# A change to a kernel

A Trainium2 kernel in raw Bass. Each change is traced through the code before it is run; then its result is given, and at the end why.

## The inputs

From the reference program:

~~~python
D_MODEL = 1024
BATCH = 1
SEQ = 1024
DEPTH = 1
DEC_BATCH = 8
DEC_SEQ = 1
PAST_LEN = 8192
PAGE_SIZE = 128
EPS = 1e-6
Q_BLOCK = 128
MLA_HEADS = 8
MLA_NOPE = 64
MLA_ROPE = 32
MLA_V = 64
Q_LORA = 256
KV_LORA = 128
ROPE_BASE = 10000.0
MLA_SCALE = (MLA_NOPE + MLA_ROPE) ** -0.5
DSA_HEADS = 8
DSA_HEAD_DIM = 64
DSA_SCALE = DSA_HEAD_DIM ** -0.5
IDX_HEADS = 8
IDX_DIM = 64
IDX_TOPK_MAX = 256
REL_BUCKETS = 32
REL_MAX_DIST = 128
N_EXPERTS = 64
TOP_K = 6
N_GROUPS = 8
TOPK_GROUPS = 4
D_EXPERT = 256
D_SHARED = 256
ROUTED_SCALE = 2.5
EXPERT_BLOCK = 128
MLA_OUT = MLA_HEADS * MLA_V
DSA_OUT = DSA_HEADS * DSA_HEAD_DIM
MIX_WIDTH = MLA_OUT + DSA_OUT
IN_SIZES = (Q_LORA, KV_LORA, MLA_ROPE, DSA_OUT, DSA_OUT, DSA_OUT, IDX_HEADS * IDX_DIM, IDX_DIM, IDX_HEADS)
D_IN = Q_LORA + KV_LORA + MLA_ROPE + 3 * DSA_OUT + IDX_HEADS * IDX_DIM + IDX_DIM + IDX_HEADS
kernel_name = 'hymba_mla_dsa_moe_adaln_step'
~~~

The reference program's inputs, by name, type and shape:

~~~text
x_prompt: float32 [1, 1024, 1024]
x_sample: float32 [8, 1, 1024]
cache_mla_latent: float32 [1, 640, 128, 128]
cache_mla_krope: float32 [1, 640, 128, 32]
cache_dsa_k: float32 [1, 640, 128, 8, 64]
cache_dsa_v: float32 [1, 640, 128, 8, 64]
cache_idx_k: float32 [1, 640, 128, 64]
page_table: int32 [8, 64]
c_prompt: float32 [1, 1024]
c_sample: float32 [8, 1024]
rel_bias: float32 [32, 8]
w_ada: float32 [1, 1024, 6144]
b_ada: float32 [1, 6144]
g_attn_norm: float32 [1, 1024]
w_in: float32 [1, 1024, 2536]
g_q_lora: float32 [1, 256]
w_q_up: float32 [1, 256, 768]
g_kv_lora: float32 [1, 128]
w_kv_up: float32 [1, 128, 1024]
g_mla_qn: float32 [1, 64]
g_mla_qr: float32 [1, 32]
g_mla_kn: float32 [1, 64]
g_mla_kr: float32 [1, 32]
g_dsa_q: float32 [1, 64]
g_dsa_k: float32 [1, 64]
w_out: float32 [1, 1024, 1024]
g_ffn_norm: float32 [1, 1024]
w_router: float32 [1, 1024, 64]
b_router: float32 [1, 64]
w_e_gu: float32 [1, 64, 1024, 512]
w_e_down: float32 [1, 64, 256, 1024]
w_s_gu: float32 [1, 1024, 512]
w_s_down: float32 [1, 256, 1024]
~~~

## The kernel

This version passes the check below. Parts that the changes do not touch are left out, as marked.

~~~python
import math
from contextlib import ExitStack
import numpy as np
import concourse.bass as bass
from concourse import mybir
F32 = mybir.dt.float32
I32 = mybir.dt.int32
U32 = mybir.dt.uint32
BF16 = mybir.dt.bfloat16
ALU = mybir.AluOpType
ACT = mybir.ActivationFunctionType
AX = mybir.AxisListType
RMAX = bass.bass_isa.ReduceOp.max
P = 128
D = 1024
KD = D // P
SEQ, NS, PAST, PAGE = 1024, 8, 8192, 128
NT = SEQ // P
NTOK = SEQ + NS
# ... lines 20 to 24 left out
MLA_SCALE = QK ** -0.5
DSA_SCALE = 64 ** -0.5
TOPK = 256
NB_REL = 32
NE, TK, NG, TKG, DE = 64, 6, 8, 4, 256
# ... lines 30 to 33 left out
NEG = -3.0e38
NC9 = NS + 1
GRP = 64
NQ = -(-(NE + (NTOK * TK - NE) // GRP) // 4)
NQ += NQ % 2
# ... lines 39 to 44 stand in the diff
        return max(d, 0)
    return min(exact + int(math.log(d / exact) / math.log(128 / exact) * (NB_REL - exact) + 1e-9), NB_REL - 1)
def shape_constants():
# ... lines 48 to 100 left out
    at, cols, n = {}, [], 0
    for k, v in c.items():
        at[k] = (n, v.shape[1])
# ... lines 104 to 115 left out
def build(nc, T):
    root = ExitStack()
    with root:
        sem_cache = {}
        def sem(name):
            if name not in sem_cache:
                sem_cache[name] = nc.alloc_semaphore(name)
            return sem_cache[name]
        stage_name = [""]
        def alloc(ctx):
            def sb(name, shape, dt=F32):
                return ctx.enter_context(nc.sbuf_tensor(stage_name[0] + name, shape, dt))
            def ps(name, dt=F32):
                return ctx.enter_context(nc.psum_tensor(stage_name[0] + name, [P, 512], dt))
            return sb, ps
        sb, _ = alloc(root)
        K = sb("K", [P, CONST.shape[1]])
        G = {"K": K, "c": lambda k: K[:, CONST_AT[k][0]:CONST_AT[k][0] + CONST_AT[k][1]]}
# ... lines 134 to 141 stand in the diff
        G["list"] = sb("list", [P, NBLK + 2], I32)
        G["pages"] = sb("pages", [P, NS // 2], I32)
# ... lines 144 to 147 left out
        for st in (stage_ada, stage_in, stage_prompt, stage_out, stage_dispatch, stage_routed,
                   stage_combine):
            stage_name[0] = st.__name__[6:] + "_"
            if st is stage_ada:
                weights_in = root.enter_context(ExitStack())
                G["Win"] = alloc(weights_in)[0]("Win", [P, KD, D_IN])
                G["x0"], G["s_x0"] = alloc(weights_in)[0]("x0", [P, D]), nc.alloc_semaphore("x_first")
# ... lines 155 to 160 stand in the diff
            if st is stage_out:
                G["z"] = sb("z", [P, NT + 1, D])
# ... lines 163 to 172 left out
            nc.clear_and_free_semaphores(list(sem_cache.values()))
# ... lines 174 to 177 left out
    def link(ins):
        n[0] += 1
        ins.then_inc(s, 1)
        eng.wait_ge(s, n[0])
    return link
def stage_ada(nc, T, G, sem, sb, ps):
# ... lines 184 to 187 left out
    W = [sb(f"Wada{i}", [P, 2048]) for i in range(KD)]
    mod = sb("mod", [P, 512])
# ... lines 190 to 194 left out
    s_k, s_c, s_w, s_b = sem("ada_const"), sem("ada_c"), [sem(f"ada_w{i}") for i in range(KD)], sem("ada_b")
    s_sc, s_cT, s_cTs, s_mm, s_mod, s_z = (sem("ada_" + n) for n in ("silu", "cT", "cTs", "mm", "mod", "z"))
    s_tr, s_gt, s_v = sem("ada_tr"), sem("ada_gt"), sem("ada_v")
    with nc.Block() as block:
        @block.sync
        def _(sp):
            sp.dma_start(K[:, :], T["const"]).then_inc(s_k, 16)
            sp.dma_start(cs[0:NS, :], T["c_sample"]).then_inc(s_c, 16)
            sp.dma_start(cs[NS:NC9, :], T["c_prompt"]).then_inc(s_c, 16)
            sp.dma_start(gr[:, :], T["g_attn_norm"][0].rearrange("(k p) -> k p", p=P)).then_inc(s_c, 16)
            for k in range(KD):
                sp.dma_start(W[k][:, :], T["w_ada"][0, k * P:(k + 1) * P, 0:2048]).then_inc(s_w[k], 16)
                if k == 0:
                    sp.wait_ge(s_z, 1)
                    for j in range(4):
                        sp.dma_start(badd[32 * j:32 * j + NC9, :], T["b_ada"][:, 512 * j:512 * j + 512].to_broadcast([NC9, 512])).then_inc(s_b, 16)
            sp.dma_start(G["x0"][:, :], T["x_prompt"][0, 0:P, :]).then_inc(G["s_x0"], 16)
        @block.scalar
        def _(act):
            act.wait_ge(s_c, 48)
            act.activation(sc[:, :], cs[:, :], ACT.Sigmoid).then_inc(s_sc, 1)
            act.wait_ge(s_w[KD - 2], 16)
            for (a, b), s in zip(in_cols(), G["s_win"]):
                act.dma_start(G["Win"][:, :, a:b], T["w_in"][0, :, a:b].rearrange("(k p) n -> p k n", p=P)).then_inc(s, 16)
        @block.tensor
        def _(pe):
            pe.wait_ge(s_k, 16)
            pe.wait_ge(s_sc, 2)
            for k in range(KD):
                m = pe.transpose(pt[:, k * NC9:(k + 1) * NC9], sc[:, k * P:(k + 1) * P], c("ident")[0:NC9, 0:NC9])
            m.then_inc(s_cT, 1)
            pe.transpose(pg[:, 0:KD], gr[:, :], c("ident")[0:KD, 0:KD]).then_inc(s_gt, 1)
            pe.wait_ge(s_cTs, 1)
            pe.wait_ge(s_z, 1)
            for k in range(KD):
                pe.wait_ge(s_w[k], 16)
                for j in range(4):
                    m = pe.matmul(pm[32 * j:32 * j + NC9, :], cT[:, k, :], W[k][:, 512 * j:512 * j + 512], start=(k == 0), stop=(k == KD - 1))
            m.then_inc(s_mm, 1)
            pe.wait_ge(s_mod, 1)
            for z in range(4):
                m = pe.transpose(pb[:, z * P:(z + 1) * P], mod[:, z * P:(z + 1) * P], c("ident"))
            m.then_inc(s_tr, 1)
        @block.vector
        def _(dve):
            link = serial(dve, s_v)
            link(dve.memset(badd[:, :], 0.0))
            link(dve.memset(pm[:, :], 0.0))
            dve.sem_inc(s_z, 1)
            dve.wait_ge(s_sc, 1)
            dve.tensor_tensor(sc[:, :], sc[:, :], cs[:, :], ALU.mult).then_inc(s_sc, 1)
            link(dve.memset(one[:, :], 1.0))
            dve.wait_ge(s_cT, 1)
            dve.tensor_copy(cT[:, :, :].rearrange("p k n -> p (k n)"), pt[:, 0:KD * NC9]).then_inc(s_cTs, 1)
            dve.wait_ge(s_gt, 1)
            link(dve.tensor_copy(gT[:, :], pg[:, 0:KD]))
            dve.wait_ge(s_b, 16 * 4)
            dve.wait_ge(s_mm, 1)
            dve.tensor_tensor(mod[:, :], pm[:, :], badd[:, :], ALU.add).then_inc(s_mod, 1)
            half = lambda j: pb[:, :].rearrange("p (z j r) -> p j z r", z=4, j=4)[:, j:j + 2, :, 0:NC9]
            rows = lambda t: t.rearrange("p (j z) r -> p j z r", j=2)
            dve.wait_ge(s_tr, 1)
            link(dve.tensor_copy(rows(G["Ba"][:, :, :]), half(0)))
            link(dve.tensor_tensor(rows(G["Aa"][:, :, :]), half(2), one[:, :].rearrange("p (j z r) -> p j z r", j=2, z=4), ALU.add))
            link(dve.tensor_tensor(G["Aa"][:, :, :], G["Aa"][:, :, :], gT[:, :].unsqueeze(2).to_broadcast([P, KD, NC9]), ALU.mult))
def tiles():
    return [(t, P if t < NT else NS) for t in range(NT + 1)]
def token_rows(prompt, sample, t):
    return prompt[t * P:(t + 1) * P, :] if t < NT else sample
def stage_in(nc, T, G, sem, sb, ps):
    c = G["c"]
    NTT = NT + 1
# ... lines 267 to 294 left out
    s_ss, s_rs, s_xn, s_t, s_h, s_p, s_e, s_eps, s_b, s_w2, s_v = (
        sem("in_" + n) for n in ("ss", "rstd", "xn", "t", "h", "p", "evac", "eps", "b", "weights", "v"))
    s_x, s_wc, s_cs = sem("in_x"), G["s_win"], [sem("in_cs0"), sem("in_cs1")]
    s_o, s_qT, s_ckT, s_q, s_root, s_rooted, s_rows, s_tT, s_te, s_rd, s_vc = (
# ... lines 299 to 570 left out
            def link(ins):
                go(ins)
                dve.wait_ge(s_v, done[0])
# ... lines 574 to 666 left out
def stage_prompt(nc, T, G, sem, sb, ps):
    FIRST = TOPK // P
    widths = [(i + 1) * P for i in range(NT)]
    at = [sum(widths[FIRST:i]) for i in range(NT)]
    U = sb("U", [P, sum(widths[FIRST:])])
    thr = sb("thrU", [P, NT - FIRST], I32)
    ctxw, sbw, _ = scoped(nc)
    with ctxw:
        W = sbw("W", [P, U.shape[1]], I32)
# ... lines 676 to 686 left out
def all_scores(nc, T, G, sem, sb, ps, U, W, FIRST, widths, at):
    c, pages, pagef, SD = G["c"], G["pages"], G["pagef"], G["SD"]
    NSEL = NT - FIRST
    NPAIR = NSEL * H // 2
    NP2, NQ, NKI = NS // 2, 4, 8
    NG = NP2 * NQ
# ... lines 693 to 712 left out
    pT, pS, pZ = [ps("dT0"), ps("dT1")], ps("dS"), ps("dZ")
    pU = [[ps(f"iS{i}{a}") for a in range(2)] for i in range(2)]
    s_k, s_k7, s_wi, s_q, s_s, s_r, s_a, s_v, s_rel, s_bd, s_bv, s_bo, s_bt = (
        sem("ix_" + n) for n in ("k", "k7", "wi", "q", "s", "relu", "acc", "v", "rel", "biasd", "biasv", "biaso", "biast"))
    s_pg, s_dq, s_idx, s_qt, s_qb, s_T, s_evd, s_eva, s_S, s_R, s_z, s_wx, s_wc, s_ws, s_sd = (
        sem("di_" + n) for n in ("pg", "q", "idx", "qt", "qb", "T", "evd", "eva", "S", "R", "z", "wx", "wc", "ws", "sd"))
# ... lines 719 to 767 left out
        def _(pool):
            pool.wait_ge(s_idx, 1)
            for g in range(NG):
                if g == NFREE:
                    pool.wait_ge(G["s_tail"], 16 * 19)
                if g >= NKI:
                    pool.wait_ge(s_T, 4 * (g - NKI + 1))
                if g >= 4:
                    pool.wait_ge(s_kg[(g - 4) % NKI], 16 * ((g - 4) // NKI + 1))
                pool.indirect_dma_start(out=KI[g % NKI][:, :, :].rearrange("p s d -> p (s d)"), out_offset=None, in_=idx_rows,
                                        in_offset=bass.IndirectOffsetOnAxis(ap=idx[:, g // NQ, g % NQ:g % NQ + 1], axis=0)).then_inc(s_kg[g % NKI], 16)
# ... lines 779 to 907 left out
            link(dve.tensor_tensor(idx[:, :, :], idxf[:, :, :], c("iota")[:, 0:NQ].unsqueeze(1).to_broadcast([P, NP2, NQ]), ALU.add))
# ... lines 909 to 994 left out
def attend(nc, T, G, sem, sb, ps, U, thr, FIRST, widths, at):
# ... lines 996 to 1004 left out
    S = [[sb(f"S{i}{a}", [P, SEQ]) for a in range(2)] for i in range(2)]
# ... lines 1006 to 1027 left out
    pS = [[ps(f"aS{a}{b}") for b in range(2)] for a in range(2)]
# ... lines 1029 to 1031 left out
    s_S, s_nm, s_P, s_T, s_evd, s_eva, s_O, s_on, s_row, s_mb, s_rs, s_mx, s_v, s_fin, s_bi, s_inv, s_inve = (sem("at_" + n) for n in names)
# ... lines 1033 to 1051 left out
    with nc.Block() as block:
# ... lines 1053 to 1237 left out
        def _(dve):
# ... lines 1239 to 1257 left out
            def scale_and_max(n):
# ... lines 1259 to 1265 left out
                for a in range(2):
                    dve.wait_ge(s_S, 2 * n + a + 1)
                    for x, (z, e) in enumerate(parts):
# ... lines 1269 to 1276 left out
                        dve.tensor_tensor_reduce(out=S[k][a][:, z:e], in0=pS[a][zb][:, z - 512 * zb:e - 512 * zb], in1=m,
                                                 scale=MLA_SCALE if g == 0 else DSA_SCALE, scalar=NEG, op0=ALU.add, op1=ALU.max,
# ... lines 1279 to 1289 left out
                link(dve.tensor_copy(zkey[:, 0:PAGE], c("iota")))
# ... lines 1291 to 1318 left out
                    link(dve.tensor_scalar(zmark[:, :, :], zmark[:, :, :], c("half32"), None, ALU.add))
# ... lines 1320 to 1342 left out
            def place(k):
# ... lines 1344 to 1387 left out
def scoped(nc):
    ctx = ExitStack()
    def sb(name, shape, dt=F32):
        return ctx.enter_context(nc.sbuf_tensor(name, shape, dt))
    def ps(name, w=512):
        return ctx.enter_context(nc.psum_tensor(name, [P, w], F32))
    return ctx, sb, ps
def sample_mla(nc, T, G, sem, sb, ps, pagef, W, thr, FIRST, widths, at):
# ... lines 1396 to 1398 left out
    NR = 11
    LC = [sb(f"LC{i}", [P, 16, KVL]) for i in range(NR)]
    LF = [sb(f"LF{i}", [P, KVL]) for i in range(2)]
    NKR = 4
# ... lines 1403 to 1436 left out
    (s_in, s_idx, s_v, s_pp, s_qt, s_T, s_ev, s_KN, s_sq, s_red, s_add, s_z, s_zi,
     s_S, s_fin, s_mx, s_am, s_M, s_ex, s_pv, s_on, s_o2, s_tm, s_g, s_rr, s_ot, s_nc, s_or, s_sb) = (sem("dm_" + n) for n in names)
    s_l = [sem(f"dm_l{j}") for j in range(8)]
    s_kr, s_f = [sem(f"dm_kr{j}") for j in range(NKR)], [sem("dm_f0"), sem("dm_f1")]
    NSEL = NT - FIRST
    SD = G["SD"]
    nb, cu, du, goal, nbh, hil = (sb("u" + n, [P, NSEL], d) for n, d in (("nb", F32), ("cu", F32), ("du", F32), ("goal", F32), ("nbh", F32), ("hil", I32)))
# ... lines 1444 to 1447 left out
    hi16 = W[:, :].bitcast(mybir.dt.int16).rearrange("p (n b) -> p n b", b=2)[:, :, 1]
# ... lines 1449 to 1456 stand in the diff
        return fc + 1 if fc < 15 else fc if fc > 15 else None
# ... lines 1458 to 1470 left out
    NCG = 9 * NP2
    def slots_in(cg):
        return 16 if cg % 9 < 8 else 1
    first = [sum(slots_in(x) for x in range(cg)) for cg in range(NCG + 1)]
# ... lines 1475 to 1493 left out
    with nc.Block() as block:
# ... lines 1495 to 1522 left out
        def _(pool):
# ... lines 1524 to 1531 left out
            def ropes(pr, j):
# ... lines 1533 to 1535 left out
                pool.indirect_dma_start(out=KC[rc % NKR][:, :, :].rearrange("p s d -> p (s d)"), out_offset=None, in_=kr_rows,
                                        in_offset=bass.IndirectOffsetOnAxis(ap=idx[:, pr, j:j + 1], axis=0)).then_inc(s_kr[rc % NKR], 16)
            def chunk(pr, j):
# ... lines 1539 to 1545 left out
                pool.indirect_dma_start(out=LC[(8 * pr + j) % NR][:, :, :].rearrange("p s d -> p (s d)"), out_offset=None, in_=lat_rows,
                                        in_offset=bass.IndirectOffsetOnAxis(ap=idx[:, pr, j:j + 1], axis=0)).then_inc(s_l[j], 16)
# ... lines 1548 to 1728 left out
            link(dve.tensor_tensor(idx[:, :, :], idxf[:, :, :], c("iota")[:, 0:8].unsqueeze(1).to_broadcast([P, NP2, 8]), ALU.add))
# ... lines 1730 to 1912 left out
def stage_out(nc, T, G, sem, sb, ps):
# ... lines 1914 to 1916 left out
    mod = {n: (sb("r_" + n, [P, D]), sb("rs_" + n, [NS, D])) for n in ("ga", "sf", "cf")}
    gf = sb("gfr", [P, D])
    mi = sb("mi", [NS, D])
    xi = [sb(f"xi{i}", [P, D]) for i in range(2)]
    x1 = G["z"]
    h2 = [sb(f"h2{i}", [P, D]) for i in range(2)]
# ... lines 1923 to 1934 left out
    S, bias, top, X = sb("yS", [P, 16, H]), sb("ybias", [P, 16, H]), sb("ytop", [P, NS, H]), sb("yX", [P, 16, 2 * H])
# ... lines 1936 to 1940 left out
    s_y8, s_rel, s_q, s_k, s_vg = sem("dy_rows"), sem("dy_rel"), [sem(f"dy_q{i}") for i in range(4)], [sem(f"dy_k{j}") for j in range(16)], [sem("dy_v0"), sem("dy_v1")]
    s_sf, s_sfp, s_sj, s_sc, s_top, s_sub, s_exp, s_p, s_pv, s_tmp, s_den, s_fold, s_mid = (
        sem("dy_" + n) for n in ("sf", "sfp", "sj", "sc", "top", "sub", "exp", "p", "pv", "tmp", "den", "fold", "mid"))
    k_rows = T["cache_dsa_k"][0].rearrange("n s h d -> (n s) (h d)")
    v_rows = T["cache_dsa_v"][0].rearrange("n s h d -> (n s) (h d)")
    pT, pM, pY, pR = [ps(f"oT{i}") for i in range(2)], ps("oM"), [ps("oY0"), ps("oY1")], ps("oR")
    names = ("m", "mt", "mte", "y", "x1", "ss", "rt", "h", "ht", "hte", "r", "lg", "v", "z", "mi")
    s_m, s_mt, s_mte, s_y, s_x1, s_ss, s_rt, s_h, s_ht, s_hte, s_r, s_lg, s_v, s_z, s_mi = (sem("ou_" + n) for n in names)
    s_in, s_xi, s_st = [sem("ou_i0"), sem("ou_i1")], [sem("ou_xi0"), sem("ou_xi1")], [sem("ou_s0"), sem("ou_s1")]
    s_w, s_ga = [sem("ou_w0"), sem("ou_w1")], sem("ou_ga")
    s_part, s_kept = sem("ou_part"), sem("ou_kept")
    xp, xs = T["x_prompt"][0], T["x_sample"].rearrange("b s d -> (b s) d")
    with nc.Block() as block:
        @block.sync
        def _(sp):
            def gate_rows():
                sp.dma_start(mod["ga"][0][:, :], T["mod"][NS:NC9, 2 * D:3 * D].to_broadcast([P, D])).then_inc(s_ga, 16)
                sp.dma_start(mod["ga"][1][:, :], T["mod"][0:NS, 2 * D:3 * D]).then_inc(s_ga, 16)
# ... lines 1959 to 2145 left out
        def _(dve):
# ... lines 2147 to 2152 left out
            nb = NB_REL - 1
# ... lines 2154 to 2218 left out
            for t, R in tiles():
# ... lines 2220 to 2243 left out
                if t:
                    dve.wait_ge(s_r, t)
                    dve.tensor_copy(lg[0:P, t - 1, :], pR[0:P, 0:NE]).then_inc(s_lg, 1)
# ... lines 2247 to 2250 left out
                dve.tensor_tensor(h2[t % 2][0:R, :], h2[t % 2][0:R, :], mod["sf"][a][0:R, :], ALU.add).then_inc(s_h, 1)
# ... lines 2252 to 2263 left out
                    own(1)
                elif t == 6:
# ... lines 2266 to 2271 stand in the diff
    sh = [P, NTT, NE]
    lent = [w[:, :, :].rearrange("p k n -> p (k n)") for w in G["ex_WG"]]
    def borrow(v, at, n, a):
        return lent[v][:, at:at + n].rearrange("p (a b) -> p a b", a=a)
    S2, SEL, GT, SV = (sb("g" + n, sh) for n in ("S2", "SEL", "GT", "SV"))
    SC, BI, S1, tot, car, pre = (borrow(2, NTT * NE * x, NTT * NE, NTT) for x in range(6))
# ... lines 2278 to 2280 left out
    top, need, sums = sb("gtop", [P, NTT, 8]), sb("gneed", [P, NTT]), sb("gsum", [P, NTT])
    nb, nbi, be = sb("gnb", [P, NE]), sb("gnbi", [P, NE], I32), sb("gbe", [P, NE])
    eb, nq, nqi = sb("geb", [P, 5]), sb("gnq", [P, 1]), sb("gnqi", [P, 1], I32)
# ... lines 2284 to 2289 stand in the diff
    B = [borrow(1, 4 * TK * P + TK * NBLK * i, TK * NBLK, TK) if i < 2 else borrow(3, TK * NBLK * (i - 2), TK * NBLK, TK) for i in range(NTT)]
    pA, pC, pZ = (ps(f"g{n}") for n in "ACZ")
    pB, pD, pE, pL = pZ[:, 0:64], pZ[:, 64:128], pA[:, 0:P], pZ[:, 256:256 + NBLK]
    WG, WD = sb("hWG", [P, KD, 2 * DE]), sb("hWD", [P, 2, D])
    X, Y = [sb(f"hX{i}", [P, D]) for i in range(2)], [sb(f"hY{i}", [P, D]) for i in range(2)]
    XT, AT = [sb(f"hXT{i}", [P, KD, P]) for i in range(2)], [sb(f"hAT{i}", [P, 2, P]) for i in range(2)]
    sg, gu, av = ([sb(f"h{n}{i}", [P, w]) for i in range(2)] for n, w in (("sg", DE), ("gu", 2 * DE), ("av", DE)))
    pX, pG, pH, pY = ps("hT"), ps("hG"), ps("hA"), [ps("hO0"), ps("hO1")]
    s_hw, s_hxt, s_hxe, s_hgu, s_hsg, s_ha1, s_ha, s_hat, s_hate, s_hy, s_hye = (
        sem("hs_" + n) for n in ("w", "xt", "xe", "gu", "sg", "a1", "a", "at", "ate", "y", "ye"))
    s_hwd, s_hx, s_hm, s_hz = sem("hs_wd"), [sem("hs_x0"), sem("hs_x1")], sem("hs_gf"), sem("hs_z")
# ... lines 2301 to 2306 stand in the diff
        @block.sync
        def _(sp):
            sp.dma_start(br[:, :], T["b_router"].to_broadcast([P, NE])).then_inc(s_in, 16)
            def load(m):
                if m >= 2:
                    sp.wait_ge(s_hxt, 2 * (m - 1))
                sp.dma_start(X[m % 2][:, :], T["h2"][m * P:(m + 1) * P, :]).then_inc(s_hx[m % 2], 16)
# ... lines 2314 to 2316 left out
            sp.dma_start(WD[:, :, :], T["w_s_down"][0].rearrange("(k p) n -> p k n", p=P)).then_inc(s_hwd, 16)
            sp.dma_start(gf[:, :], T["mod"][NS:NC9, 5 * D:6 * D].to_broadcast([P, D])).then_inc(s_hm, 16)
# ... lines 2319 to 2324 stand in the diff
            sp.dma_start(G["nblk"][0:1, 0:1], G["expert"][4:5, 0:1]).then_inc(s_m, 16)
            sp.wait_ge(s_m, 80)
            expert = [sp.value_load(G["loads"][0:1, v * NQ:v * NQ + 1], min_val=0, max_val=NE - 1) for v in range(4)]
# ... lines 2328 to 2333 stand in the diff
            def take_x(m):
                if m < NTT:
                    for n in range(2):
# ... lines 2337 to 2339 left out
                        act.activation(XT[m % 2][:, 4 * n:4 * n + 4, :], pX[:, :].rearrange("p (k r) -> p k r", k=4), ACT.Copy).then_inc(s_hxe, 1)
            def take_gu(m):
# ... lines 2342 to 2345 left out
                act.activation(gu[m % 2][:, :], pG[:, :], ACT.Copy).then_inc(s_hsg, 1)
            def take_a(m):
# ... lines 2348 to 2350 left out
                act.activation(AT[m % 2][:, :, :], pH[:, 0:2 * P].rearrange("p (k r) -> p k r", k=2), ACT.Copy).then_inc(s_hate, 1)
            def take_y(m):
                if m >= 2:
                    act.wait_ge(s_hz, 2 * (m - 1))
                for n in range(2):
                    act.wait_ge(s_hy, 2 * m + n + 1)
                    act.activation(Y[m % 2][:, n * 512:(n + 1) * 512], pY[n][:, :], ACT.Copy).then_inc(s_hye, 1)
# ... lines 2358 to 2367 left out
        def _(pool):
            pool.wait_ge(s_hm, 32)
            def add_shared(m):
                R = P if m < NT else NS
                pool.wait_ge(s_hye, 2 * (m + 1))
                pool.tensor_tensor(Y[m % 2][0:R, :], Y[m % 2][0:R, :], gf[:, :] if m < NT else gfs[:, :], ALU.mult).then_inc(s_hz, 1)
                pool.wait_ge(s_hz, 2 * m + 1)
                pool.tensor_tensor(z[0:R, m, :], z[0:R, m, :], Y[m % 2][0:R, :], ALU.add).then_inc(s_hz, 1)
            for m in range(NTT):
                pool.wait_ge(s_hsg, 2 * m + 2)
                pool.tensor_tensor(sg[m % 2][:, :], sg[m % 2][:, :], gu[m % 2][:, 0:DE], ALU.mult).then_inc(s_ha1, 1)
                pool.wait_ge(s_ha1, m + 1)
                if m >= 2:
                    pool.wait_ge(s_hat, m - 1)
                pool.tensor_tensor(av[m % 2][:, :], sg[m % 2][:, :], gu[m % 2][:, DE:2 * DE], ALU.mult).then_inc(s_ha, 1)
                if m and m < NT:
                    add_shared(m - 1)
        @block.tensor
        def _(pe):
# ... lines 2387 to 2432 left out
            def lists():
                pe.wait_ge(s_eb, 1)
                pe.transpose(pE[0:5, :], eb[:, :], c("ident")).then_inc(s_et, 1)
# ... lines 2436 to 2456 left out
        def _(dve):
# ... lines 2458 to 2463 stand in the diff
            g4 = lambda a: a[:, :, :].rearrange("p t (g e) -> p t g e", g=NG)
            bc = lambda a: a[:, :, :].unsqueeze(3).to_broadcast([P, NTT, NG, NE // NG])
            link(dve.tensor_reduce(m1[:, :, :], g4(BI), AX.X, ALU.max))
# ... lines 2467 to 2499 left out
            link(dve.tensor_tensor(GT[:, :, :], SC[:, :, :], S1[:, :, :], ALU.mult))
            link(dve.tensor_reduce(sums[:, :], GT[:, :, :], AX.X, ALU.add))
# ... lines 2502 to 2507 stand in the diff
            link(dve.tensor_copy(f(pre)[:, 0:512], pC[:, :]))
            link(dve.tensor_copy(f(pre)[:, 512:W], pD))
# ... lines 2510 to 2521 left out
                link(dve.tensor_scalar(reach[:, v:v + 1], nq[:, :], float(v), c("part"), ALU.mult, ALU.add))
# ... lines 2523 to 2525 left out
            link(dve.tensor_scalar(first[:, :], first[:, :], 1.0, c("row0"), ALU.min, ALU.subtract))
            link(dve.tensor_scalar(first[:, :], first[:, :], 0.0, None, ALU.max))
            link(dve.scalar_tensor_tensor(out=eb[:, 0:4], in0=first[:, :], scalar=float(NE), in1=eb[:, 0:4], op0=ALU.mult, op1=ALU.add))
# ... lines 2529 to 2534 stand in the diff
            link(dve.tensor_tensor(SV[:, :, :], SV[:, :, :], SEL[:, :, :], ALU.mult))
            for t in range(NTT):
                link(dve.max(slotf[:, t, :], SV[:, t, :]))
# ... lines 2538 to 2554 left out
            for t in range(NTT):
                dve.tensor_tensor(A[t][:, :, :], c("iota").unsqueeze(1).to_broadcast([P, TK, P]),
                                  posf[:, t, 0:TK].unsqueeze(2).to_broadcast([P, TK, P]), ALU.is_equal)
                for k in range(TK):
                    m = dve.tensor_scalar(B[t][:, k, :], c("iota")[:, 0:NBLK], blkf[:, t, k:k + 1], tokf[:, t:t + 1], ALU.is_equal, ALU.mult)
# ... lines 2560 to 2574 stand in the diff
                link(dve.tensor_tensor(Y[m % 2][0:R, :], Y[m % 2][0:R, :], gf[:, :] if m < NT else gfs[:, :], ALU.mult))
                link(dve.tensor_tensor(z[0:R, m, :], z[0:R, m, :], Y[m % 2][0:R, :], ALU.add))
def stage_routed(nc, T, G, sem, sb, ps):
    c, pre = G["c"], "ex_"
# ... lines 2579 to 2581 left out
    X = [sb(f"{pre}X{i}", [P, D]) for i in range(4)]
    XT = [sb(f"{pre}XT{i}", [P, KD, P]) for i in range(2)]
    sg = [sb(f"{pre}sg{i}", [P, DE]) for i in range(2)]
    av = [sb(f"{pre}av{i}", [P, DE]) for i in range(2)]
# ... lines 2586 to 2591 stand in the diff
    s_w, s_wd, s_x = ([sem(f"{pre}{n}{i}") for i in range(4)] for n in ("w", "wd", "x"))
    s_st = [sem(f"{pre}st{i}") for i in range(2)]
    s_z, s_wd0 = sem(pre + "z"), [sem(f"{pre}wd_first{i}") for i in range(4)]
    s_gh, s_wb = sem(pre + "gu_half"), [sem(f"{pre}w_low{i}") for i in range(4)]
# ... lines 2596 to 2598 left out
    def run(eng, pair):
        used = eng.value_load(G["nblk"][0:1, 0:1], min_val=0, max_val=NQ)
        with eng.Fori(0, NQ // 2) as i:
            for q in range(2):
                with eng.If(i * 2 + q < used):
                    pair(i, q)
    with nc.Block() as block:
        @block.sync
        def _(sp):
            def weights(i, j):
                load = [sp.value_load(G["loads"][0:1, bass.ds(i * 2 + (v * NQ + j), 1)], min_val=0, max_val=2 * NE - 1) for v in range(4)]
                for u in range(2):
                    for m, (used, landed) in enumerate(((s_gh, s_w), (s_gu, s_wb))):
                        sp.wait_ge(used, i * 4 + (2 * j + u + 3))
                        for v in (2 * u, 2 * u + 1):
                            if m == 0:
                                sp.wait_ge(G["s_wg"][v], 16)
                            rows = T["w_e_gu"][0, bass.ds(load[v] % NE, 1)].rearrange("a (p k) n -> p (a k) n", p=P)
                            sp.dma_start(WG[v][:, half(m), :], rows[:, half(m), :],
                                         cond=load[v] >= NE, bounds_check="skip_entire_dma").then_inc(landed[v], 16)
                for v in range(4):
                    sp.wait_ge(s_y, i * 8 + (4 * j + 2 * (v // 2) + 5))
                    sp.wait_ge(s_wd0[v], 16)
                    sp.dma_start(WD[v][:, :, :], T["w_e_down"][0, bass.ds(load[v] % NE, 1)].rearrange("a (p k) n -> p (a k) n", p=P),
                                 cond=load[v] >= NE, bounds_check="skip_entire_dma").then_inc(s_wd[v], 16)
            expert = [sp.value_load(G["loads"][0:1, v * NQ:v * NQ + 1], min_val=0, max_val=NE - 1) for v in range(4)]
            for v in range(4):
                sp.dma_start(WD[v][:, :, :], T["w_e_down"][0, bass.ds(expert[v], 1)].rearrange("a (p k) n -> p (a k) n", p=P)).then_inc(s_wd0[v], 16)
            run(sp, weights)
        @block.gpsimd
        def _(pool):
# ... lines 2630 to 2639 stand in the diff
                    fetch(b)
            for u in range(2):
                pool.tensor_copy(ix[u][:, :], G["list"][:, u:u + 1]).then_inc(s_ix, 1)
# ... lines 2643 to 2649 stand in the diff
                pe.sem_inc(s, start)
            def turn_first(u):
# ... lines 2652 to 2657 left out
            def pair(i, q):
                n0 = i * 4 + 2 * q
# ... lines 2660 to 2667 left out
                def gate_up(u, n):
                    for v in range(2):
                        pe.wait_ge((s_wb if n else s_w)[2 * u + v], i * 32 + (q * 16 + 16))
                    if n == 0:
                        pe.wait_ge(s_a, n0 + 1)
# ... lines 2673 to 2684 left out
                def down(u, n):
                    if n == 0:
                        pe.wait_ge(s_ate, n0 + u + 1 + 1)
                        for v in range(2):
                            pe.wait_ge(s_wd[2 * u + v], i * 32 + (q * 16 + 16))
                    pe.wait_ge(s_ye, (n0 + u) * 2 + n + 1)
# ... lines 2691 to 2705 left out
            run(pe, pair)
        @block.scalar
# ... lines 2708 to 2715 stand in the diff
                    act.wait_ge(s_gu, n0 + u + 1 + GU0)
                    act.wait_ge(s_a1, n0 + 1)
                    act.activation(sg[u][:, :], pG[u][:, 0:DE], ACT.Sigmoid).then_inc(s_sg, 1)
                def take_a(u):
                    act.wait_ge(s_at, n0 + u + 1 + 1)
                    act.wait_ge(s_y, n0 * 2 + Y0)
                    act.activation(AT[u][:, :, :], pA[:, 0:2 * P].rearrange("p (k r) -> p k r", k=2), ACT.Copy).then_inc(s_ate, 1)
                def take_y(u, n):
# ... lines 2724 to 2746 stand in the diff
                for n in range(2):
                    dve.wait_ge(s_xt, 2 * u + n + 1 + XT0)
                    take_x(u, n)
            def pair(i, q):
                n0 = i * 4 + 2 * q
                for u in range(2):
                    dve.wait_ge(s_sg, n0 + u + 1)
                    dve.tensor_tensor(sg[u][:, :], sg[u][:, :], pG[u][:, 0:DE], ALU.mult).then_inc(s_a1, 1)
# ... lines 2755 to 2761 stand in the diff
                        take_x(u, n)
            run(dve, pair)
    with nc.Block() as block:
        @block.sync
        def _(sp):
            pairs = sp.value_load(G["nblk"][0:1, 0:1], min_val=1, max_val=NQ)
            for u in range(2):
# ... lines 2769 to 2844 stand in the diff
        'g_kv_lora', 'w_kv_up', 'g_mla_qn', 'g_mla_qr', 'g_mla_kn', 'g_mla_kr', 'g_dsa_q', 'g_dsa_k', 'w_out', 'g_ffn_norm',
# ... lines 2846 to 2856 left out
    arrays, T = {}, {}
# ... lines 2858 to 2860 left out
        T[name] = nc.dram_tensor(f"in_{name}", a.shape, mybir.dt.from_np(a.dtype), kind="ExternalInput").ap()
# ... lines 2862 to 2866 left out
        T[name] = nc.dram_tensor(f"s_{name}", shape, F32).ap()
# ... lines 2868 to 2872 left out
~~~

## The check

Each version is built for the chip and then run in the instruction-level simulator with its race detector on. The run must end, and the outputs must be finite and agree with the reference within bounds. A version can fail by a data race, a semaphore race, a deadlock, NaN or inf, wrong values, a read of memory that it has not written, or a refusal by the build. The simulator fills memory that was never written with NaN and refuses most reads of bytes that still belong to an earlier tile. The race detector takes semaphore waits and drains, with what follows from them, as order. Queue order serves between TensorE's matmuls and transposes, except in the row-tile case below; on another engine it does not order a compute instruction's write after an earlier compute instruction's read, whatever the distance. It also counts as data races, when nothing orders them, two engines on one PSUM bank and 32-partition quadrant, reads included; two matmuls from different row tiles of one tiling mode into one bank and quadrant; and two Pool instructions in which different Q7 cores both read or both write the same 16 partitions, the cores being counted from each operand's start partition. A wait on an engine's compute instruction covers its earlier compute instructions. Most reads of SBUF or PSUM bytes last written under another tensor's name are refused, padding included.

## Change 1, to the kernel above

~~~diff
--- before.py
+++ after.py
@@ -39,6 +39,7 @@
 NBLK = 2 * NQ
 SLOTS = NBLK * P
 BIGM = 1.0e9
+LANE1, SPARE = (NT + 1) * P, 2 * (NT + 1) * P
 def t5_bucket(d):
     exact = NB_REL // 2
     if d < exact:
@@ -134,8 +135,6 @@
         for n in ("Aa", "Ba", "cT"):
             G[n] = sb(n, [P, KD, NC9])
         G["lg"] = sb("lg", [P, NT + 1, NE])
-        G["gate"] = sb("gate", [P, NT + 1, TK])
-        G["slot"] = sb("slot", [P, NT + 1, 8], I32)
         G["expert"] = sb("expert", [5, P], I32)
         G["loads"] = sb("loads", [1, 4 * NQ], I32)
         G["nblk"] = sb("nblk", [1, 2], I32)
@@ -155,6 +154,8 @@
                 G["s_tail"] = nc.alloc_semaphore("in_last_stores")
                 G["s_win"] = [nc.alloc_semaphore(f"win{g}") for g in range(len(in_cols()))]
             if st is stage_dispatch:
+                for n, w, dt in (("reach", NE, F32), ("begin", NE, F32), ("group", 2, F32), ("to", NBLK, I32)):
+                    G[n] = root.enter_context(nc.sbuf_tensor(n, [P, w], dt, side="right"))
                 weights_ex = root.enter_context(ExitStack())
                 G["ex_WG"] = [alloc(weights_ex)[0](f"exWG{i}", [P, KD, 2 * DE]) for i in range(4)]
                 G["s_wg"] = [nc.alloc_semaphore(f"wg_first{i}") for i in range(4)]
@@ -1449,8 +1450,7 @@
     lo16 = W[:, :].bitcast(mybir.dt.uint16).rearrange("p (n b) -> p n b", b=2)[:, :, 0]
     flat = W[:, :].bitcast(F32)
     s_ct, s_nb, s_cv, s_sc, s_zr, s_zd = (sem("dm_" + n) for n in ("ct", "nb", "cv", "sc", "zr", "zd"))
-    full = 2 * -(-NTOK * TK // (4 * GRP))
-    spans = [(b, min(b + 2, NBLK)) for b in range(full, NBLK, 2)]
+    spans = [(b, min(b + 3, SPARE // P + 1)) for b in range(0, SPARE // P + 1, 3)]
     bits = c("bits").bitcast(I32)
     COUNT_AT = (1, 3, 6, 8, 11, 13)
     def upper(fc):
@@ -2266,6 +2266,8 @@
                     sample_rows()
             dve.wait_ge(s_r, NT + 1)
             dve.tensor_copy(lg[0:NS, NT, :], pR[0:NS, 0:NE]).then_inc(s_lg, 1)
+def gate_rows(T):
+    return T["x1"].rearrange("a b -> (a b)").rearrange("(n e) -> n e", e=NE)[0:(NT + 1) * P, :]
 def stage_dispatch(nc, T, G, sem, sb, ps):
     c, lg = G["c"], G["lg"]
     NTT = NT + 1
@@ -2284,6 +2286,7 @@
     reach, first = sb("greach", [P, 4]), sb("gfirst", [P, 4])
     cut, back, place, lane = sb("gcut", [P, 3]), sb("gback", [P, 1]), sb("gplace", [P, NTT, 8]), sb("glane", [P, NTT, 8])
     tokf = sb("gtokf", [P, NTT])
+    start, away, used = sb("gstart", [P, NE]), sb("gaway", [P, 2]), sb("gused", [P, NBLK])
     slotf, posf, blkf = (sb("g" + n, [P, NTT, 8]) for n in ("slotf", "posf", "blkf"))
     slot, part = sb("gslot", [P, NTT, 8], I32), sb("gpart", [P, NTT, 8], I32)
     A = [borrow(i // 5, TK * P * (i % 5), TK * P, TK) for i in range(NTT)]
@@ -2301,6 +2304,7 @@
     z, gf, gfs = G["z"], sb("hgf", [P, D]), sb("hgfs", [NS, D])
     names = ("in", "v", "sg", "sel", "cnt", "eb", "AB", "lt", "m", "et", "ex")
     s_in, s_v, s_sg, s_sel, s_cnt, s_eb, s_AB, s_lt, s_m, s_et, s_ex = (sem("gd_" + n) for n in names)
+    s_gt, s_gts = sem("gd_gt"), sem("gd_gts")
     W = NTT * NE
     f = lambda a: a[:, :, :].rearrange("p t e -> p (t e)")
     with nc.Block() as block:
@@ -2319,6 +2323,8 @@
             sp.dma_start(gfs[:, :], T["mod"][0:NS, 5 * D:6 * D]).then_inc(s_hm, 16)
             for m in range(2, NTT):
                 load(m)
+            sp.wait_ge(s_gt, 1)
+            sp.dma_start(gate_rows(T).rearrange("(t p) e -> p t e", p=P), GT[:, :, :]).then_inc(s_gts, 16)
             sp.wait_ge(s_ex, 1)
             for v in range(4):
                 sp.dma_start(G["loads"][0:1, v * NQ:(v + 1) * NQ], G["expert"][v:v + 1, 0:NQ]).then_inc(s_m, 16)
@@ -2328,6 +2334,7 @@
             sp.wait_ge(s_lt, 1)
             for v in range(4):
                 sp.dma_start(G["ex_WG"][v][:, :, :], T["w_e_gu"][0, bass.ds(expert[v], 1)].rearrange("a (p k) n -> p (a k) n", p=P)).then_inc(G["s_wg"][v], 16)
+            sp.wait_ge(s_gts, 16)
         @block.scalar
         def _(act):
             act.activation(SC[:, :, :], lg[:, :, :], ACT.Sigmoid).then_inc(s_sg, 1)
@@ -2458,6 +2465,7 @@
             link = serial(dve, s_v)
             link(dve.memset(ones[:, :], 1.0))
             link(dve.tensor_scalar(tokf[:, :], c("iota")[:, 0:NTT], float(P), c("part"), ALU.mult, ALU.add))
+            link(dve.tensor_scalar(tokf[:, :], tokf[:, :], 1.0, None, ALU.add))
             dve.wait_ge(s_in, 16)
             dve.wait_ge(s_sg, 1)
             link(dve.tensor_tensor(BI[:, :, :], SC[:, :, :], br[:, :].unsqueeze(1).to_broadcast(sh), ALU.add))
@@ -2502,6 +2510,7 @@
             link(dve.reciprocal(sums[:, :], sums[:, :]))
             link(dve.tensor_tensor(GT[:, :, :], GT[:, :, :], sums[:, :].unsqueeze(2).to_broadcast(sh), ALU.mult))
             link(dve.tensor_scalar(GT[:, :, :], GT[:, :, :], ROUTED_SCALE, None, ALU.mult))
+            dve.sem_inc(s_gt, 1)
             dve.wait_ge(s_cnt, 1)
             link(dve.tensor_copy(f(tot)[:, 0:512], pA[:, :]))
             link(dve.tensor_copy(f(tot)[:, 512:W], pB))
@@ -2529,6 +2538,7 @@
             link(dve.tensor_copy(eb[:, 4:5], nq[:, :]))
             dve.sem_inc(s_eb, 1)
             link(dve.tensor_tensor(nb[:, :], be[:, :], nb[:, :], ALU.subtract))
+            link(dve.tensor_copy(start[:, :], nb[:, :]))
             link(dve.tensor_scalar(nb[:, :], nb[:, :], float(GRP), 1.0, ALU.mult, ALU.add))
             link(dve.tensor_tensor(SV[:, :, :], pre[:, :, :], car[:, :, :], ALU.add))
             link(dve.tensor_tensor(SV[:, :, :], SV[:, :, :], nb[:, :].unsqueeze(1).to_broadcast(sh), ALU.add))
@@ -2560,15 +2570,20 @@
                 m.then_inc(s_AB, 1)
             dve.wait_ge(s_et, 1)
             dve.tensor_copy(G["expert"][:, :], pE[0:5, :]).then_inc(s_ex, 1)
-            for k in range(TK):
-                link(dve.tensor_tensor(S2[:, :, :], SV[:, :, :], slotf[:, :, k:k + 1].to_broadcast(sh), ALU.is_equal))
-                link(dve.tensor_tensor(S2[:, :, :], S2[:, :, :], GT[:, :, :], ALU.mult))
-                link(dve.tensor_reduce(G["gate"][:, :, k], S2[:, :, :], AX.X, ALU.add))
-            link(dve.tensor_scalar(place[:, :, :], place[:, :, :], 0.0, None, ALU.max))
-            link(dve.tensor_copy(G["slot"][:, :, :], place[:, :, :]))
+            link(dve.tensor_copy(G["begin"][:, :], start[:, :]))
+            link(dve.tensor_copy(G["reach"][:, :], be[:, :]))
+            link(dve.tensor_scalar(away[:, 0:1], c("half32"), 1.0 / 16.0, None, ALU.mult))
+            link(dve.tensor_tensor(G["group"][:, 0:1], away[:, 0:1], nq[:, :], ALU.mult))
+            link(dve.scalar_tensor_tensor(out=G["group"][:, 1:2], in0=nq[:, :], scalar=2.0, in1=G["group"][:, 0:1], op0=ALU.mult, op1=ALU.add))
+            link(dve.tensor_scalar(away[:, 1:2], c("part"), float(SPARE), None, ALU.add))
+            link(dve.tensor_scalar(away[:, 0:1], away[:, 0:1], float(LANE1), -1.0, ALU.mult, ALU.add))
+            link(dve.tensor_tensor(away[:, 0:1], away[:, 0:1], away[:, 1:2], ALU.subtract))
+            link(dve.memset(G["list"][:, NBLK:NBLK + 2], 0))
             dve.wait_ge(s_lt, 1)
-            link(dve.memset(G["list"][:, NBLK:NBLK + 2], 0))
-            link(dve.tensor_copy(G["list"][:, 0:NBLK], pL))
+            link(dve.tensor_scalar(G["list"][:, 0:NBLK], pL, -1.0, 0.0, ALU.add, ALU.max))
+            link(dve.tensor_scalar(used[:, :], pL, 0.5, None, ALU.is_ge))
+            link(dve.scalar_tensor_tensor(out=used[:, :], in0=pL, scalar=away[:, 0:1], in1=used[:, :], op0=ALU.add, op1=ALU.mult))
+            link(dve.tensor_scalar(G["to"][:, :], used[:, :], away[:, 1:2], None, ALU.add))
             for m in (NT - 1, NT):
                 R = P if m < NT else NS
                 dve.wait_ge(s_hye, 2 * (m + 1))
@@ -2586,6 +2601,11 @@
     AT = [sb(f"{pre}AT{i}", [P, 2, P]) for i in range(2)]
     Y = [sb(f"{pre}Y{i}", [P, D]) for i in range(2)]
     ix = [sb(f"{pre}ix{i}", [P, 1], I32) for i in range(4)]
+    iy = [sb(f"{pre}iy{i}", [P, 1], I32) for i in range(2)]
+    GR = [sb(f"{pre}GR{i}", [P, NE]) for i in range(4)]
+    gs, gate = [sb(f"{pre}gs{i}", [P, NE]) for i in range(2)], [sb(f"{pre}gate{i}", [P, 1]) for i in range(2)]
+    group, reach, begin = G["group"], G["reach"], G["begin"]
+    s_g, s_gv, s_gc, s_iy = [sem(f"{pre}g{i}") for i in range(4)], sem(pre + "gv"), sem(pre + "gc"), sem(pre + "iy")
     pX, pG, pA, pY = [ps(pre + "pX0"), ps(pre + "pX1")], [ps(pre + "pG0"), ps(pre + "pG1")], ps(pre + "pA"), [ps(pre + "pY0"), ps(pre + "pY1")]
     names = ("ix", "xt", "xe", "gu", "sg", "a1", "a", "at", "ate", "y", "ye", "k")
     s_ix, s_xt, s_xe, s_gu, s_sg, s_a1, s_a, s_at, s_ate, s_y, s_ye, s_k = (sem(pre + n) for n in names)
@@ -2630,10 +2650,25 @@
             def fetch(b):
                 pool.indirect_dma_start(out=X[b][:, :], out_offset=None, in_=T["h2"],
                                         in_offset=bass.IndirectOffsetOnAxis(ap=ix[b][:, 0:1], axis=0)).then_inc(s_x[b], 16)
+                pool.indirect_dma_start(out=GR[b][:, :], out_offset=None, in_=gate_rows(T),
+                                        in_offset=bass.IndirectOffsetOnAxis(ap=ix[b][:, 0:1], axis=0)).then_inc(s_g[b], 16)
+            def add_rows(i, q):
+                for u in range(2):
+                    pool.wait_ge(s_st[1 - u], (i * 2 + q) * 16 + (16 + 16 * u))
+                    pool.tensor_copy(iy[u][:, :], G["to"][:, bass.ds(i * 4 + (2 * q + u), 1)]).then_inc(s_iy, 1)
+                    pool.wait_ge(s_iy, i * 4 + (2 * q + u + 1))
+                    pool.wait_ge(s_ye, i * 8 + (4 * q + 2 * u + 2 + 2))
+                    pool.sem_inc(s_k, 1)
+                    pool.indirect_dma_start(out=out[0:SPARE + P, :], out_offset=bass.IndirectOffsetOnAxis(ap=iy[u][:, 0:1], axis=0), in_=Y[u][:, :],
+                                            in_offset=None, compute_op=ALU.add).then_inc(s_st[u], 16)
+            def pair(i, q):
+                gather_next(i, q)
+                add_rows(i, q)
             def gather_next(i, q):
                 for u in range(2):
                     b, ahead = 2 * (1 - q) + u, 2 * q + 2 + u
                     pool.wait_ge(s_xt, i * 8 + (2 * ahead + 1))
+                    pool.wait_ge(s_gc, i * 4 + (2 * q + 1))
                     pool.tensor_copy(ix[b][:, :], G["list"][:, bass.ds(i * 4 + ahead, 1)]).then_inc(s_ix, 1)
                     pool.wait_ge(s_ix, i * 4 + (ahead + 1))
                     pool.sem_inc(s_k, 1)
@@ -2643,7 +2678,9 @@
                 pool.wait_ge(s_ix, u + 1)
                 pool.sem_inc(s_k, 1)
                 fetch(u)
-            run(pool, gather_next)
+                pool.indirect_dma_start(out=Y[u][:, :], out_offset=None, in_=T["h2"],
+                                        in_offset=bass.IndirectOffsetOnAxis(ap=ix[u][:, 0:1], axis=0)).then_inc(s_st[u], 16)
+            run(pool, pair)
         @block.tensor
         def _(pe):
             for s, start in ((s_xt, XT0), (s_gu, GU0), (s_gh, GU0), (s_at, 1), (s_y, Y0)):
@@ -2708,8 +2745,6 @@
         def _(act):
             act.sem_inc(s_ye, 2)
             act.sem_inc(s_ate, 1)
-            for u in range(2):
-                act.dma_start(T["pad"][u:u + 1, :], c("iota")[0:1, :]).then_inc(s_st[u], 16)
             def pair(i, q):
                 n0 = i * 4 + 2 * q
                 def sigmoid(u):
@@ -2724,23 +2759,22 @@
                     act.wait_ge(s_y, (n0 + u) * 2 + n + 1 + Y0)
                     if n == 0:
                         act.wait_ge(s_st[u], (i * 2 + q) * 16 + 16)
-                    act.activation(Y[u][:, n * 512:(n + 1) * 512], pY[n][:, :], ACT.Copy).then_inc(s_ye, 1)
+                        act.wait_ge(s_gc, n0 + u + 1 + 1)
+                    act.activation(Y[u][:, n * 512:(n + 1) * 512], pY[n][:, :], ACT.Copy, scale=gate[u][:, 0:1]).then_inc(s_ye, 1)
                 sigmoid(0)
                 sigmoid(1)
                 for u in range(2):
                     take_a(u)
                     for n in range(2):
                         take_y(u, n)
-                for u in range(2):
-                    act.wait_ge(s_ye, (n0 + u) * 2 + 2 + 2)
-                    act.dma_start(out.rearrange("(t p) d -> t p d", p=P)[bass.ds(n0 + u, 1)].rearrange("a p d -> p (a d)"),
-                                  Y[u][:, :]).then_inc(s_st[u], 16)
             run(act, pair)
         @block.vector
         def _(dve):
             dve.sem_inc(s_xe, 2)
             dve.sem_inc(s_a1, 1)
             dve.sem_inc(s_a, 1)
+            dve.sem_inc(s_gv, 1)
+            dve.sem_inc(s_gc, 1)
             def take_x(u, n):
                 dve.tensor_copy(XT[u][:, 4 * n:4 * n + 4, :], pX[n][:, :].rearrange("p (k r) -> p k r", k=4)).then_inc(s_xe, 1)
             for u in range(2):
@@ -2755,7 +2789,21 @@
                     dve.wait_ge(s_a1, n0 + u + 1 + 1)
                     dve.wait_ge(s_at, n0 + 1)
                     dve.tensor_tensor(av[u][:, :], sg[u][:, :], pG[u][:, DE:2 * DE], ALU.mult).then_inc(s_a, 1)
+                def gates(u):
+                    b, at = 2 * q + u, 3 * (2 * q + u)
+                    dve.wait_ge(s_g[b], i * 16 + 16)
+                    dve.wait_ge(s_gv, i * 12 + (at + 1))
+                    dve.scalar_tensor_tensor(out=gs[u][:, :], in0=reach[:, :], scalar=group[:, u:u + 1], in1=GR[b][:, :],
+                                             op0=ALU.is_gt, op1=ALU.mult).then_inc(s_gv, 1)
+                    dve.wait_ge(s_gv, i * 12 + (at + 2))
+                    dve.scalar_tensor_tensor(out=gs[u][:, :], in0=begin[:, :], scalar=group[:, u:u + 1], in1=gs[u][:, :],
+                                             op0=ALU.is_le, op1=ALU.mult).then_inc(s_gv, 1)
+                    dve.wait_ge(s_gv, i * 12 + (at + 3))
+                    dve.tensor_scalar(group[:, u:u + 1], group[:, u:u + 1], 1.0, None, ALU.add).then_inc(s_gv, 1)
+                    dve.wait_ge(s_ye, i * 8 + (4 * q + 2 * u + 1))
+                    dve.tensor_reduce(gate[u][:, :], gs[u][:, :], AX.X, ALU.add).then_inc(s_gc, 1)
                 for u in range(2):
+                    gates(u)
                     for n in range(2):
                         dve.wait_ge(s_xt, i * 8 + (4 * q + 4 + 2 * u + n + 1 + XT0))
                         dve.wait_ge(s_gu, n0 + u + 1 + GU0)
@@ -2769,76 +2817,39 @@
                 sp.wait_ge(s_st[u], pairs * 16 + 16)
             sp.sem_inc(s_z, 1)
 def stage_combine(nc, T, G, sem, sb, ps):
-    c = G["c"]
-    NE_ = 3
-    NV = 2
     z = G["z"]
-    acc = [sb(f"cacc{i}", [P, D]) for i in range(2)]
-    E = [sb(f"cE{i}", [P, TK, D]) for i in range(NE_)]
-    W = [sb(f"cW{i}", [P, TK - NV, P]) for i in range(2)]
+    NR = 4
+    E = [[sb(f"cE{i}{v}", [P, D]) for v in range(2)] for i in range(NR)]
     gf, gfs = sb("cgf", [P, D]), sb("cgfs", [NS, D])
-    pS = [[ps(f"cS{i}{n}") for n in range(2)] for i in range(2)]
-    s_m, s_v, s_w, s_p, s_t, s_a, s_z, s_o = (sem("cb_" + n) for n in ("m", "v", "w", "p", "t", "a", "z", "o"))
-    s_ev, s_ep = [sem(f"cb_ev{i}") for i in range(NE_)], [sem(f"cb_ep{i}") for i in range(NE_)]
+    s_m, s_v, s_e, s_z, s_o = sem("cb_m"), sem("cb_v"), [sem(f"cb_e{i}") for i in range(NR)], sem("cb_z"), sem("cb_o")
     y_p, y_s = T["o0"][0], T["o1"].rearrange("b s d -> (b s) d")
     with nc.Block() as block:
         @block.sync
         def _(sp):
-            sp.dma_start(gf[:, :], T["mod"][NS:NC9, 5 * D:6 * D].to_broadcast([P, D])).then_inc(s_m, 16)
-            sp.dma_start(gfs[:, :], T["mod"][0:NS, 5 * D:6 * D]).then_inc(s_m, 16)
             for t, R in tiles():
-                sp.wait_ge(s_z, t + 1)
-                sp.dma_start(token_rows(y_p, y_s, t), z[0:R, t, :]).then_inc(s_o, 16)
-            sp.wait_ge(s_o, 16 * (NT + 1))
-        @block.gpsimd
-        def _(pool):
-            for t, R in tiles():
-                if t >= NE_:
-                    pool.wait_ge(s_p, t - NE_ + 1)
-                    pool.wait_ge(s_a, t - NE_ + 1)
-                for k in list(range(NV, TK)) + list(range(NV)):
-                    pool.indirect_dma_start(out=E[t % NE_][0:R, k, :], out_offset=None, in_=T["yblk"],
-                                            in_offset=bass.IndirectOffsetOnAxis(ap=G["slot"][0:R, t, k:k + 1], axis=0)
-                                            ).then_inc((s_ev if k < NV else s_ep)[t % NE_], 16)
+                if t >= NR:
+                    sp.wait_ge(s_z, t - NR + 1)
+                for v, first in enumerate((0, LANE1)):
+                    sp.dma_start(E[t % NR][v][0:R, :], T["yblk"][first + t * P:first + t * P + R, :]).then_inc(s_e[t % NR], 16)
+                if t == 0:
+                    sp.dma_start(gf[:, :], T["mod"][NS:NC9, 5 * D:6 * D].to_broadcast([P, D])).then_inc(s_m, 16)
+                    sp.dma_start(gfs[:, :], T["mod"][0:NS, 5 * D:6 * D]).then_inc(s_m, 16)
         @block.scalar
         def _(act):
             for t, R in tiles():
-                if t >= 2:
-                    act.wait_ge(s_p, t - 1)
-                for k in range(NV, TK):
-                    a = act.activation(W[t % 2][0:R, k - NV, 0:R], c("ident")[0:R, 0:R], ACT.Copy, scale=G["gate"][0:R, t, k:k + 1])
-                a.then_inc(s_w, 1)
-        @block.tensor
-        def _(pe):
-            for t, R in tiles():
-                pe.wait_ge(s_w, t + 1)
-                pe.wait_ge(s_ep[t % NE_], 16 * (TK - NV) * (t // NE_ + 1))
-                if t >= 2:
-                    pe.wait_ge(s_t, t - 1)
-                for n in range(2):
-                    for k in range(NV, TK):
-                        m = pe.matmul(pS[t % 2][n][0:R, :], W[t % 2][0:R, k - NV, 0:R], E[t % NE_][0:R, k, n * 512:(n + 1) * 512],
-                                      start=(k == NV), stop=(k == TK - 1))
-                m.then_inc(s_p, 1)
+                act.wait_ge(s_z, t + 1)
+                act.dma_start(token_rows(y_p, y_s, t), z[0:R, t, :]).then_inc(s_o, 16)
+            act.wait_ge(s_o, 16 * (NT + 1))
         @block.vector
         def _(dve):
             link = serial(dve, s_v)
-            dve.wait_ge(s_m, 32)
             for t, R in tiles():
-                a = acc[t % 2][0:R, :]
-                dve.wait_ge(s_ev[t % NE_], 16 * NV * (t // NE_ + 1))
-                link(dve.tensor_scalar(a, E[t % NE_][0:R, 0, :], G["gate"][0:R, t, 0:1], None, ALU.mult))
-                dve.scalar_tensor_tensor(out=a, in0=E[t % NE_][0:R, 1, :], scalar=G["gate"][0:R, t, 1:2], in1=a,
-                                         op0=ALU.mult, op1=ALU.add).then_inc(s_a, 1)
-                dve.wait_ge(s_a, t + 1)
-                dve.wait_ge(s_p, t + 1)
-                for n in range(2):
-                    m = dve.tensor_tensor(a[:, n * 512:(n + 1) * 512], a[:, n * 512:(n + 1) * 512], pS[t % 2][n][0:R, :], ALU.add)
-                    if n == 0:
-                        link(m)
-                m.then_inc(s_t, 1)
-                dve.wait_ge(s_t, t + 1)
-                link(dve.tensor_tensor(a, a, gf[:, :] if t < NT else gfs[:, :], ALU.mult))
+                a, b = (e[0:R, :] for e in E[t % NR])
+                dve.wait_ge(s_e[t % NR], 32 * (t // NR + 1))
+                link(dve.tensor_tensor(a, a, b, ALU.add))
+                if t == 0:
+                    dve.wait_ge(s_m, 32)
+                link(dve.tensor_tensor(a, a, gf[0:R, :] if t < NT else gfs[:, :], ALU.mult))
                 dve.tensor_tensor(z[0:R, t, :], z[0:R, t, :], a, ALU.add).then_inc(s_z, 1)
 _INS = ['x_prompt', 'x_sample', 'cache_mla_latent', 'cache_mla_krope', 'cache_dsa_k', 'cache_dsa_v', 'cache_idx_k',
         'page_table', 'c_prompt', 'c_sample', 'rel_bias', 'w_ada', 'b_ada', 'g_attn_norm', 'w_in', 'g_q_lora', 'w_q_up',
~~~

### Trace

1. Hunks in order.
 - Constants: LANE1 = 1152, SPARE = 2304.
 - G["gate"] and G["slot"] go; right-side `reach`, `begin`, `group`, `to` come.
 - `spans` now covers 19 blocks of 128 rows, by threes.
 - `gate_rows(T)` views T["x1"] as [1152, 64].
 - Dispatch: `start`, `away`, `used`, `s_gt`, `s_gts`; GT stored to DRAM; `tokf` raised by 1; new tail computes begin, reach, group, list and to.
 - Routed: `iy`, GR[4], gs[2], gate[2], `s_g`, `s_gv`, `s_gc`, `s_iy`; Pool gathers gate rows and scatter-adds; the Activation queue's stores and pad DMAs go; Vector gains `gates(u)`; evacuation is scaled.
 - Combine: two linear loads per tile, one add, no PE or Pool.

2. Sizes. NQ: 64 + 6128//64 = 159, /4 gives 40; NBLK = 80, SLOTS = 10240. The scatter target has 2432 rows, 19 blocks. Spans are (0,3) … (15,18), (18,19), covering every row that adds or reads can touch. The zero fill's body and its count are left out.

3. GT store. The last GT write is `link(...ROUTED_SCALE...)`, whose wait precedes `dve.sem_inc(s_gt, 1)`; SP waits for 1, stores, and ends on `sp.wait_ge(s_gts, 16)`. GT has its own allocation, not a borrowed one, so the weight loads into ex_WG do not reach it. Could SP's new wait jam? Vector reaches it needing `s_in`, which SP issued first, and `s_sg`; the printed lines between need nothing later from SP.

4. List arithmetic. An empty slot gives pL = 0, token k gives k+1. list = max(pL−1, 0). With away1 = 2304+p and away0 = h·1152 −1 −away1, a used slot gives to = k + h·1152, and an unused one 2304+p. Here h is half32/16; the constant's values are left out, and the factor 1/16 needs 16 in the upper half. All three reads of pL follow `dve.wait_ge(s_lt, 1)` and have one PSUM input each; `used` is written before it is read. The memset of columns 80 and 81 merely moves earlier.

5. Can one scatter name a row twice? Each half of a block is one 64-row group of one expert, so its tokens differ; the two halves differ by 1152; spare rows differ by p. The Trainium skill's DMA page says that duplicate indices in one accumulating DMA lose addends, so this separation is what matters, and it holds.

6. Order between scatters. s_st[u] starts at 16 from the Y gather. At pair n, u=0 waits s_st[1] ≥ 16n+16, u=1 waits s_st[0] ≥ 16n+32. For n=0: 16, then 32; n=1: 32, then 48; last n=39: 640, then 656. Every add therefore waits for the full count of the one before it, which also frees `iy[u]` before its next copy.

7. Y. `act.wait_ge(s_st[u], ...16n+16)` means the previous add from Y[u], or at n=0 the gather, has finished. Pool waits s_ye ≥ 8i+4q+2u+4; with the start of 2, blocks 0 and 1 give 4 and 6, exactly both halves. Matches.

8. Prefetch buffers. Block `ahead` replaces GR[b] of block n0−2+u. `s_gc ≥ n0+1`, starting at 1, means all gates before n0 are reduced. s_g: b=0 gets 16 in the prologue and 32 at (0,1); Vector asks 16i+16, so 16 at i=0, 32 at i=1. b=2 gets 16 at (0,0), before Vector's pair-0 q=1 wait of 16. ix[b] is read by X, GR and first by Y gathers; s_xt, s_gc and the pool's s_st waits in `add_rows(0,0)` precede its rewrite.

9. Vector chain. s_gv starts at 1; block 0 waits 1, 2, 3 and leaves 4; block 1 waits 4, 5, 6; block 4 (i=1) waits 13, and twelve steps have left 13. The reduce reads gs after the wait for at+3, past the second product. Is gs[0] rewritten before its reduce has read it? The next pair waits for block 1's group update, which is later on Vector than reduce(0); for gs[1], the wait on gates(0)'s update in the next pair covers reduce(1).

10. gate[u] against its readers. The needed count is 2(n0+u), and the code asks one more, `i * 8 + (4 * q + 2 * u + 1)`. Could that extra half deadlock? Block 1 needs s_ye ≥ 3, the first half of block 0. That evacuation needs s_gc ≥ 2 (gates(0), already done) and PE's down(0,0), whose visible needs are s_ate, s_wd and s_ye ≥ 1. PE's interleave is left out, but turning next block 1 into pX needs take_x(0,·), which Vector runs before gates(1). No visible cycle. Activation's s_gc ≥ n0+u+2 matches block n0+u.

11. Pool now blocks in add_rows before the next prefetch. Pair n's prefetch is issued before its adds, and the adds need only pair n's evacuations; PE's turns in pair n+1 come after. No cycle.

12. Gate choice. Block u, half h at step m belongs to group (2u+h)·nq + m: group[:,0] = h·nq, group[:,1] = 2nq + h·nq, each raised by 1 per pair. begin ≤ group < reach picks one expert. `start` is copied before nb is scaled to slots, so units agree with be.

13. Last prefetch: who waits for the final GR gather? Vector never consumes it, and the closing block's explicit waits are on s_st. Followed further: the last scatter is issued later on the same Pool queue. The Trainium skill's DMA page states that SWDGE has all 16 engines post an increment, each landing after that engine's earlier writes, so s_st's full count covers the gather's data on the chip. Whether the detector credits that is not stated. As to reuse, the visible routed buffers X, XT, sg, av, AT, Y before GR take 38 KiB, and the weights WD, if placed earlier as their use suggests, 32 more; combine uses 40 KiB. Overlap is then absent, though WD's line is left out. The final clear of s_g is the other open point.

14. Combine. Slots hold two loads, 32 per use: t=0 waits 32, t=4 waits 64, t=8 waits 96. Refill of t=4 waits s_z ≥ 1, after tile 0's last read of a. Rows stop at 1152+1024+8 = 2184. gf and gfs are waited at 32; stores follow s_z ≥ t+1 and end on the full s_o. Routed's closing wait, pairs·16+16 for both u, precedes these reads of yblk. The removed waits belonged to removed buffers.

15. Space. Root loses 504 bytes and gains 840 per partition; routed gains about 1.5 KiB; dispatch 584 bytes. The total cannot be formed.

16. Weighing. No certain fault appears. The riskiest new access is the serial accumulate into yblk, closed by `pool.wait_ge(s_st[1 - u], ...)`; the remaining doubts are the unconsumed last GR gather, half32's value and the unseen zero fill. The forecast is a pass.

Verdict before the run: it passes the check (chance of passing: 71 in 100).

### Result

The version passed the check.

## Why change 1 passed

A near version was refused by the build:

~~~text
AssertionError: ran out of SBUF while allocating tensor in_rt (dt.float32[128, 8, 32]); need 1024B, have 960B (base=228384, top=229344)
  line 2880, in kernel: build(nc, T)
  line 165, in build: st(nc, T, G, sem, *alloc(ctx))
  line 290, in stage_in: rt = sb("rt", [P, H, ROPE])
  line 128, in sb: return ctx.enter_context(nc.sbuf_tensor(stage_name[0] + name, shape, dt))
~~~

From that version to this one (the hunks that bear on the fault; 7 others are left out):

~~~diff
--- before.py
+++ after.py
@@ -136,6 +136,4 @@
             G[n] = sb(n, [P, KD, NC9])
         G["lg"] = sb("lg", [P, NT + 1, NE])
-        G["reach"], G["begin"], G["group"] = sb("reach", [P, NE]), sb("begin", [P, NE]), sb("group", [P, 2])
-        G["to"] = sb("to", [P, NBLK], I32)
         G["expert"] = sb("expert", [5, P], I32)
         G["loads"] = sb("loads", [1, 4 * NQ], I32)
@@ -157,4 +155,6 @@
                 G["s_win"] = [nc.alloc_semaphore(f"win{g}") for g in range(len(in_cols()))]
             if st is stage_dispatch:
+                for n, w, dt in (("reach", NE, F32), ("begin", NE, F32), ("group", 2, F32), ("to", NBLK, I32)):
+                    G[n] = root.enter_context(nc.sbuf_tensor(n, [P, w], dt, side="right"))
                 weights_ex = root.enter_context(ExitStack())
                 G["ex_WG"] = [alloc(weights_ex)[0](f"exWG{i}", [P, KD, 2 * DE]) for i in range(4)]
~~~

The near version failed for SBUF space. In it `reach`, `begin`, `group` and `to` were allocated with `sb(...)` beside `G["lg"]`, so they stood in SBUF before `stage_in`. They take 256 + 256 + 8 + 320 = 840 bytes per partition; the removed `gate` and `slot` free 216 + 288 = 504, a net growth of 336 without padding. The message shows `in_rt` needing 1024 bytes with 960 left (229344 − 228384): 64 short.

This version allocates the four only under `if st is stage_dispatch:`, with `root.enter_context(nc.sbuf_tensor(n, [P, w], dt, side="right"))`. During `stage_in` they therefore do not exist, and the root is 504 bytes smaller than in the passing kernel. Without padding, about 1800 bytes remain where the near version had 960. Entering them on `root` keeps them alive through `stage_routed`, whose Vector and Pool code reads them.

The rule, that a tensor must fit between the printed base and top, comes from the message. The near version stopped at this allocation and was never simulated, and seven of the hunks that separate it from this version are left out, so what each of those prevents is not shown.

On a chip. No chip run of this version is shown, and a pass in the simulator leaves that open.

The trace in hindsight. The forecast was right, but no step examined space in `stage_in`, the place shown tight. Step 15 is misleading there: "Root loses 504 bytes and gains 840 per partition". The 840 come only at `stage_dispatch`; before that the root only loses 504. Its 1.5 KiB and 584 bytes recount correctly (1552 and 584), and the later total indeed cannot be formed.

Steps 6 to 10 and 14 carry the ordering part: the waits 16n+16 and 16n+32, the s_gv count of 13, and the 32, 64, 96 of combine all recount. Steps 2, 4 and 13 left the zero fill, half32's value, and the credit and clear for the last GR gather open; the pass settles these for the checker and this input only. Step 13's buffer placement was a guess.

To carry over. When a change adds tensors that outlive one stage, check at which stage they are allocated and whether an earlier, nearly full stage must carry them; net the bytes against those removed at that moment.
